# A change to a kernel

A Trainium2 kernel in raw Bass. Each change is traced through the code before it is run; then its result is given, and at the end why.

## The inputs

From the reference program:

~~~python
D_MODEL = 2048
BATCH = 1
SEQ = 512
DEPTH = 2
DEC_BATCH = 8
DEC_SEQ = 8
PAST_LEN = 2048
PAGE_SIZE = 128
D_A = D_MODEL // 2
HD_A = 64
N_Q_A = D_A // HD_A
N_KV_A = 4
GROUP_A = N_Q_A // N_KV_A
WINDOW = 128
D_B = D_MODEL // 2
DK_B = 128
DV_B = 128
H_B = D_B // DV_B
D_QKV_B = 2 * H_B * DK_B + H_B * DV_B
DN_CONV = 4
DN_CHUNK = 64
D_C = D_MODEL
CF_CONV = 31
N_EVEN = (DEPTH + 1) // 2
N_ODD = DEPTH // 2
D_IN_EVEN = N_Q_A * HD_A + 2 * N_KV_A * HD_A + D_A + D_QKV_B + 2 * H_B + D_B
D_IN_ODD = 3 * D_C
EPS = 1e-6
kernel_name = 'hybrid_swa_gdn_conformer_step'
_drawn_inputs = setup_inputs
def setup_inputs(seed: int = 0) -> dict:
    key = jax.random.key(seed)
    ks = jax.random.split(key, 24)
    f32 = jnp.float32
    def nrm(k, shape, scale):
        return jax.random.normal(k, shape, f32) * scale
    buf = min(WINDOW, PAST_LEN)
    dt = jnp.exp(jax.random.uniform(ks[12], (N_EVEN, H_B), f32, math.log(1e-3), math.log(1e-1)))
    return {
        'x_prompt': nrm(ks[0], (BATCH, SEQ, D_MODEL), 1.0),
        'x_sample': nrm(ks[1], (DEC_BATCH, DEC_SEQ, D_MODEL), 1.0),
        'cache_win_k': nrm(ks[2], (N_EVEN, DEC_BATCH, buf, N_KV_A, HD_A), 1.0),
        'cache_win_v': nrm(ks[3], (N_EVEN, DEC_BATCH, buf, N_KV_A, HD_A), 1.0),
        'state_dn': nrm(ks[4], (N_EVEN, DEC_BATCH, H_B, DK_B, DV_B), 0.1),
        'state_dn_conv': nrm(ks[5], (N_EVEN, DEC_BATCH, DN_CONV - 1, D_QKV_B), 1.0),
        'state_cf_conv': nrm(ks[6], (N_ODD, DEC_BATCH, CF_CONV - 1, D_C), 1.0),
        'norm_gain': 1.0 + nrm(ks[7], (DEPTH, D_MODEL), 0.02),
        'w_in_even': nrm(ks[8], (N_EVEN, D_MODEL, D_IN_EVEN), D_MODEL ** -0.5),
        'w_out_even': nrm(ks[9], (N_EVEN, D_A + D_B, D_MODEL), (D_A + D_B) ** -0.5),
        'attn_sinks': nrm(ks[10], (N_EVEN, N_Q_A), 0.5),
        'dn_conv_w': nrm(ks[11], (N_EVEN, DN_CONV, D_QKV_B), DN_CONV ** -0.5),
        'dn_a_log': jnp.log(jax.random.uniform(ks[13], (N_EVEN, H_B), f32, 1.0, 16.0)),
        'dn_dt_bias': dt + jnp.log(-jnp.expm1(-dt)),
        'dn_norm_gain': 1.0 + nrm(ks[14], (N_EVEN, DV_B), 0.02),
        'w_in_odd': nrm(ks[15], (N_ODD, D_MODEL, D_IN_ODD), D_MODEL ** -0.5),
        'w_out_odd': nrm(ks[16], (N_ODD, D_C, D_MODEL), D_C ** -0.5),
        'cf_conv_w': nrm(ks[17], (N_ODD, CF_CONV, D_C), CF_CONV ** -0.5),
        'cf_conv_b': nrm(ks[18], (N_ODD, D_C), 0.02),
        'cf_ln_gain': 1.0 + nrm(ks[19], (N_ODD, D_C), 0.02),
        'cf_ln_bias': nrm(ks[20], (N_ODD, D_C), 0.02),
        'final_norm_gain': 1.0 + nrm(ks[21], (D_MODEL,), 0.02),
    }
def setup_inputs(seed=0):
    import zlib
    import numpy as np
    out = dict(_drawn_inputs(seed))
    spreads = {}
    factors = {'attn_sinks': 32.622,
     'dn_norm_gain': 7.064,
     'cf_conv_b': 4.439,
     'cf_ln_gain': 31.198,
     'cf_ln_bias': 30.246,
     'final_norm_gain': 7.609}
    for name, (base, spread) in spreads.items():
        noise = np.random.default_rng([zlib.crc32(name.encode()), seed]).standard_normal(out[name].shape)
        drawn = base * np.exp(spread * noise) if base else spread * noise
        out[name] = jnp.asarray(drawn.astype(out[name].dtype))
    for name, factor in factors.items():
        out[name] = (out[name] * factor).astype(out[name].dtype)
    return out
~~~

## The kernel

This version passes the check below. Parts that the changes do not touch are left out, as marked.

~~~python
from contextlib import ExitStack
import numpy as np
import concourse.bass as bass
from concourse import mybir
F32 = mybir.dt.float32
F32R = mybir.dt.float32r
ALU = mybir.AluOpType
ACT = mybir.ActivationFunctionType
AX_X = mybir.AxisListType.X
P = 128
D = 2048
KT = D // P
NB, NT = 8, 8
SEQ = 512
NC = SEQ // P
NS = NB * NT
HP, HS = SEQ // 2, NS // 2
# ... lines 18 to 24 left out
LEVELS, FIRST = 7, 3
BLOCK = 1 << FIRST
HP2 = P // 2
# ... lines 28 to 36 left out
C_LVL = C_CAU + 256
C_BLK = C_LVL + (LEVELS - FIRST) * 128
C_TRIS = C_BLK + 256 + BLOCK
# ... lines 40 to 43 left out
C_AB = C_SEQ4 + NB // 2
C_BLKS, C_BLKM = C_AB + 16, C_AB + 80
# ... lines 46 to 69 left out
LV = range(FIRST, LEVELS)
PE_HEAD = (["kv_tok", "gram"] + [f"{s}{i}" for i in LV for s in ("a", "x")]
           + ["u0", "so0"] + [f"{s}{c}" for c in range(1, NC) for s in ("s", "u", "so")] + ["o_chan"])
IN_BLOCKS = range(FIRST, 5)
assert LEVELS == 7
DVE_HEAD = (["dmask", "ssum", "vs", "Mt", "attn", "kg", "qsum", "mc", "solve", "Xt", "X"]
            + [n for i in LV for n in [f"X{i}"] + [f"T{i}"] * (i in IN_BLOCKS)]
            + ["vp0", "S0", "o0"] + [f"{s}{c}" for c in range(1, NC) for s in ("r", "vp", "S", "o")]
            + ["on", "y"])
ACT_HEAD = ["ksq", "qsq", "decay"] + [f"A{i}" for i in LV] + [f"q{c}" for c in range(1, NC)] + ["osq"]
# ... lines 80 to 108 left out
ACT_PLAN |= {PE_AT[f"s{c}"]: [f"q{c}"] for c in range(1, NC)} | {29: ["osq"]}
DVE_PLAN = {2: ["dmask", "ssum"], 3: ["vs", "Mt", "attn", "kg", "qsum"], 5: ["mc", "solve", "Xt", "X"]}
DVE_PLAN |= {PE_AT[f"x{i}"]: [f"X{i}"] + [f"T{i}"] * (i in IN_BLOCKS) for i in LV} | {PE_AT["u0"]: ["vp0"], PE_AT["so0"]: ["S0", "o0"]}
for _c in range(1, NC):
# ... lines 113 to 137 left out
POOL_PLAN |= {PE_AT[f"a{l - 2}"] + 1: [f"L{l}"] for l in range(5, LEVELS)} | {28: ["qnrm"], 29: ["f1", "f2", "f3", "f4", "f5"]}
# ... lines 139 to 158 left out
def hybrid_step(nc, x, wt, w_ab, const, param, dn_prev, state_in, k_cache, v_cache, cf_prev,
# ... lines 160 to 162 left out
    with ExitStack() as ctx:
# ... lines 164 to 176 left out
        arena = sb("arena", [P, 12076])
        acc = ctx.enter_context(nc.psum_tensor("acc", [P, 2, 2, 512], F32))
        gp = ctx.enter_context(nc.psum_tensor("gp", [P, 4, 512], F32))
# ... lines 180 to 183 left out
        def halves(ap):
            return ap.rearrange("p (a c) -> p a c", a=2)
        def half_blocks(ap, level, half):
            return ap.rearrange("p (n a b) -> p n a b", a=2, b=1 << level)[:, :, half, :]
        def bank4(lo, n=1):
            return gp[:, lo:lo + n, :].rearrange("p b (c t) -> p (b c) t", t=P)
        o = 0
        def cut(n, *dims):
            nonlocal o
            a = arena[:, o:o + n]
            o += n
            assert o <= 11500, o
            return a
        conv_in = cut(3 + SEQ + NB * (3 + NT) + 1)
        cin_p = conv_in[:, 0:3 + SEQ]
        cin_s = conv_in[:, 3 + SEQ:3 + SEQ + NB * (3 + NT)].rearrange("p (b t) -> p b t", b=NB)
        kqv0 = cut(3 * SEQ).rearrange("p (s t) -> p s t", s=3)
        conv_y = cut(SEQ + NS)
        conv_t = cut(SEQ + NS)
        kqv1 = cut(3 * SEQ).rearrange("p (s t) -> p s t", s=3)
        kqv = [kqv0, kqv1]
        kg = cut(SEQ).rearrange("p (c t) -> p c t", t=P)
# ... lines 206 to 212 stand in the diff
        dnc = cut(3 * H * 27).rearrange("p (n s t) -> p n s t", s=9, t=3)
        samp = cut(H * 3 * NS).rearrange("p (s h t) -> p s h t", h=H, s=3)
        gates = cut(H * 35).rearrange("p (h k c) -> p h k c", h=H, k=7)
        KG, KNG, KEG, KNEG, KEK, KEL, KBETA = range(7)
        fa = full[:, 0:8, :].rearrange("p k t -> p (k t)")
        dec = fa[:, 0:512].rearrange("p (c t) -> p c t", t=P)
        mt = fa[:, 512:1024].rearrange("p (c t) -> p c t", t=P)
        mtl = [fa[:, 1024 + 512 * i:1536 + 512 * i].rearrange("p (c t) -> p c t", t=P) for i in range(2)]
        g_row = fa[:, 2048:2560].rearrange("p (c t) -> p c t", t=P)
        g_turned = arena[0:H, 10364:10876]
        x_d, a1_d = (fa[:, 2560 + 256 * i:2816 + 256 * i].rearrange("p (c t) -> p c t", t=HP2) for i in range(2))
# ... lines 224 to 229 stand in the diff
        hs = small[:, 0:35].rearrange("p (k c) -> p k c", k=7)
        cw = [small[:, 40:52], small[:, 52:64]]
        ssum, nrm, rn = small[:, 64:72], small[:, 72:80], small[:, 80:88]
        bp, bn = small[:, 88:92], small[:, 92:96]
        osum, f_a, f_b = small[:, 96:100], small[:, 100:104], small[:, 104:108]
        mhalf = small[:, 108:124]
        dng = small[:, 124:125]
        ea = small[:, 128:136]
        lg, lb = small[:, 136:152], small[:, 152:168]
        sm4 = small[:, 168:464]
        cb = 0
        def tiny(n):
            nonlocal cb
            cb += n
            assert cb <= 296
            return sm4[:, cb - n:cb]
        nmax, esum, esink, dsink = ([tiny(4), tiny(4)] for _ in range(4))
        amax, nmax_s, esum_s, amax_s, dsink_s = tiny(4), tiny(8), tiny(8), tiny(8), tiny(8)
        sos, rn_s, bn_s, bp_s, fa_s, fb_s = (tiny(PAIRS) for _ in range(6))
        nrm_s, sum_s, ssum_s = (tiny(2 * PAIRS) for _ in range(3))
        gst = tiny(PAIRS * 7).rearrange("p (g k) -> p g k", g=PAIRS)
        egl_s = tiny(64).rearrange("p (h b) -> p h b", h=H)
# ... lines 252 to 273 left out
        dve_t, act_t, pool_t = Tally(sem("dve_order")), Tally(sem("act_order")), Tally(sem("pool_order"))
# ... lines 275 to 278 left out
        prev_put, last_taken = sem("prev_put"), sem("last_taken")
# ... lines 280 to 286 left out
        gated, halved = sem("gated"), sem("halved")
# ... lines 288 to 312 left out
        v_tok = arena[:, 2304:3328].rearrange("p (c r d) -> p c r d", c=NC, r=2)
# ... lines 314 to 332 left out
        z_h, mc_h, row_h, prod_h = (arena[:, 10364 + 32 * i:10396 + 32 * i].rearrange("p (c t) -> p c t", t=BLOCK)
                                    for i in range(4))
        z_s, mc_s, row_s, prod_s = (arena[:, 3840 + 32 * i:3872 + 32 * i].rearrange("p (g t) -> p g t", t=BLOCK)
# ... lines 336 to 349 left out
        gmask = arena[0:NS, 6936:7000].rearrange("p (h b) -> p h b", h=H)
# ... lines 351 to 362 left out
        c_odd = arena[:, o + 8 * TOK + 4 * SEQ:o + 8 * TOK + 4 * SEQ + NS]
# ... lines 364 to 368 left out
        HALF_CHUNKS = (range(0, 3), range(3, 6))
        LAST_NORM_CHUNKS = [0, P, LAST_SPLIT - P, LAST_SPLIT, TOK - P]
        LAST_CHUNKS = (range(0, 3), range(3, 5))
        r6_half = [arena[:, i * TOK:i * TOK + 3 * P].rearrange("p (c t) -> p c t", t=P) for i in (5, 4)]
        HALF_ROOTS = [r6_half[0][:, c, :] for c in range(3)] + [r6_half[1][:, c, :] for c in range(3)]
# ... lines 374 to 377 left out
        def token_half(a):
            return slice(a * HALF, (a + 1) * HALF)
        def part(a, last):
            return (slice(0, LAST_SPLIT), slice(LAST_SPLIT, TOK))[a] if last else token_half(a)
# ... lines 382 to 388 left out
        def _(sp):
# ... lines 390 to 463 left out
            for a, first, step in ((0, 0, 1), (1, 1, 2)):
                for k in range(first, KT, step):
                    sp.wait_ge(scaled, SCALED_END + KT * a + k + 1)
                    sp.dma_start(y[k][:, part(a, True)], full[:, k, part(a, True)]).then_inc(fin_stored, 16)
# ... lines 468 to 470 left out
        def _(pe):
            def proj(m, s, e, frees_act=False):
# ... lines 473 to 477 left out
                for k in (2 * e, 2 * e + 1):
                    wk = slice(k * P, (k + 1) * P)
# ... lines 480 to 490 left out
            def first_tile(n, turn):
# ... lines 492 to 495 left out
                for step in range(KT + LOW_LAG[turn]):
                    for low, pos in ((False, step), (True, step - LOW_LAG[turn])):
# ... lines 498 to 500 left out
                        wk = slice(k * P, (k + 1) * P)
# ... lines 502 to 515 left out
            def channel_sums(source, start, stop, chunks=range(6), sums=gp[:, 3, :], last=False):
                for c in chunks:
                    lo = (LAST_NORM_CHUNKS if last else NORM_CHUNKS)[c]
                    ins = pe.matmul(sums[:, c:c + 1], source[:, lo:lo + P], one_col, start=(start and c == chunks[0]),
                                    stop=(stop and c == chunks[-1]))
                return ins
            def spread_roots(norm, chunks=range(6)):
                pe.wait_ge(root_wide, norm + 1)
                last = norm >= NORM_END
                for c in chunks:
                    a = int(c >= 3)
                    lo = (LAST_NORM_CHUNKS if last else NORM_CHUNKS)[c] - part(a, last).start
                    wide = r6_wide[:, c, :] if len(chunks) == 6 else HALF_ROOTS[c]
                    ins = pe.matmul(gp[:, a, lo:lo + P], wide, ident,
                                    start=True, stop=True)
                ins.then_inc(root_out, 1)
            def half_sums(turn, a):
                pe.wait_ge(sq_summed, SUM_BASE[turn] + KT - 1 + a)
                last = turn == 3
                chunks = (LAST_CHUNKS if last else HALF_CHUNKS)[a]
                channel_sums(ssq, True, False, chunks, last=last)
                pe.wait_ge(sq_done, SQ_BASE[turn] + KT + 2 * a)
                channel_sums(sqb[1], False, True, chunks, last=last).then_inc(norm_sum, 1)
            def half_tile(n, a, between=()):
                m, s = n // 2, n % 2
                for k in range(KT):
# ... lines 542 to 545 left out
                    wk = slice(k * P, (k + 1) * P)
                    for j, (w, x_) in enumerate(((w_hi, act_hi), (w_hi, act_lo), (w_lo, act_hi))):
                        ins = pe.matmul(acc[:, s, a, 0:part_width(a, n >= N_OUT1)], w[:, s, wk],
                                        x_[:, k, part(a, n >= N_OUT1)],
# ... lines 550 to 557 left out
            def half_part(turn, n, a, low, between=()):
                m, s = n // 2, n % 2
                for k in range(KT):
                    wk = slice(k * P, (k + 1) * P)
# ... lines 562 to 579 left out
            def gate_columns(q):
# ... lines 581 to 583 left out
                for a in range(2):
                    for g in range(4):
                        k = 4 * q + g
                        rows = slice(32 * g, 32 * g + 32)
# ... lines 588 to 591 left out
            def start_tile():
                lag = LOW_LAG[0]
                for step in range(KT + lag):
                    if step < KT:
                        k = step
                        wk = slice(k * P, (k + 1) * P)
# ... lines 598 to 607 left out
                    if k >= 0:
                        wk = slice(k * P, (k + 1) * P)
# ... lines 610 to 626 left out
            def gates_by_token():
                pe.wait_ge(ab_out, 1)
                pe.wait_ge(cst_in, 16)
                for c in range(NC):
                    pe.matmul(gp[:, 0, 16 * c:16 * c + 16], ab_t[:, c * P:(c + 1) * P], ab_sel, start=True, stop=True)
                for i in range(2):
                    ins = pe.matmul(gp[i * NS:(i + 1) * NS, 0, 64:80], ab_t[:, SEQ:SEQ + NS], ab_sel, start=True, stop=True)
                ins.then_inc(prep_pe, 1)
            def gate_sums():
                pe.wait_ge(prep, 2)
                gk = gates[:, :, KG, 0:4]
                gks = gates[0:NS, :, KG, 4]
                pe.matmul(gp[:, 1, 80:144], ones[0:NS, :], gmask.rearrange("p h b -> p (h b)"), start=True, stop=True)
                for c in range(NC):
# ... lines 641 to 643 left out
                for i in range(2):
                    rows = slice(i * NS, (i + 1) * NS)
                    pe.matmul(gp[rows, 1, 64:72], cst[0:NS, C_TRIS:C_TRIS + NS], gks, start=True, stop=True)
                    ins = pe.matmul(gp[rows, 1, 72:80], cst[0:NS, C_ONES:C_ONES + NS], gks, start=True, stop=True)
                ins.then_inc(prep_pe, 1)
            def head_step(it, kb, name):
                kt, qt, vt = kqv[kb][:, 0, :], kqv[kb][:, 1, :], kqv[kb][:, 2, :]
                ck = lambda c: slice(c * P, (c + 1) * P)
                cd = lambda c: slice(c * HP2, (c + 1) * HP2)
                if name == "kv_tok":
                    pe.wait_ge(conv_silu, 3 * it + 3)
                    if not (isinstance(it, int) and it == 0):
                        pe.wait_ge(dve_h.sem, dve_h.at("y", it - 1))
                    else:
                        pe.wait_ge(prep, 4)
                    for c in range(NC):
                        pe.transpose(gp[:, 0, ck(c)], kt[:, ck(c)], ident)
                    for c in range(NC):
                        pe.transpose(gp[:, 1, ck(c)], vt[:, ck(c)], ident)
                    for c in range(NC):
                        ins = pe.transpose(gp[:, 3, ck(c)], qt[:, ck(c)], ident)
                elif name == "gram":
                    pe.wait_ge(act_h.sem, act_h.at("qsq", it))
                    for c in range(NC):
                        ins = pe.matmul(gp[:, 2 + c // 2, (c % 2) * 256:(c % 2) * 256 + 256], kt[:, ck(c)],
                                        kqv[kb][:, 0:2, ck(c)], start=True, stop=True)
                elif name[0] == "a":
                    l = int(name[1])
# ... lines 672 to 680 stand in the diff
                elif name[0] == "x":
                    l = int(name[1])
                    pe.wait_ge(act_h.sem, act_h.at(f"A{l}", it))
# ... lines 684 to 702 stand in the diff
                        ins = pe.transpose(gp[:, 0, ck(c)], on[:, c, :], ident)
                elif name[0:2] == "so":
                    c = int(name[2])
                    pe.wait_ge(dve_h.sem, dve_h.at(f"vp{c}", it))
                    pe.matmul(gp[:, 3, 0:P], kg[:, c, :], vp, start=True, stop=True)
                    ins = pe.matmul(gp[:, 0, 0:P], attn[:, c, :], vp, start=True, stop=True)
                elif name[0] == "s":
                    c = int(name[1])
                    pe.wait_ge(dve_h.sem, dve_h.at(f"o{c - 1}", it))
                    if c > 1:
                        pe.wait_ge(act_h.sem, act_h.at(f"q{c - 1}", it))
                    pe.matmul(gp[:, 0, 0:P], kt[:, ck(c)], st, start=True, stop=True)
                    ins = pe.matmul(gp[:, 1, 0:P], qt[:, ck(c)], st, start=True, stop=True)
                elif name[0] == "u":
                    c = int(name[1])
                    pe.wait_ge(dve_h.sem, dve_h.at(f"X{LEVELS - 1}" if c == 0 else f"r{c}", it))
                    ins = pe.matmul(gp[:, 2, 0:P], xt[:, c, :], vs[:, 0, :] if c == 0 else rr,
                                    start=True, stop=True)
                ins.then_inc(pe_h.sem, 1)
            def head_unit(hp, it=None, kb=0):
                for ti in range(4):
                    for e in range(8):
# ... lines 725 to 741 left out
            def samp_step(name, g=None):
                pair = lambda g: slice(2 * g, 2 * g + 2)
                col = lambda g: slice(g * P, (g + 1) * P)
                head_rows = [slice(i * NS, (i + 1) * NS) for i in range(2)]
# ... lines 746 to 757 left out
                elif name == "gcum":
# ... lines 759 to 761 left out
                    for g in range(PAIRS):
                        for rows in head_rows:
                            ins = pe.matmul(gp[rows, 0, g * NS:(g + 1) * NS], gB_s[rows, g, :],
                                            cst[rows, C_TRIS:C_TRIS + NS], start=True, stop=True)
                elif name == "st":
# ... lines 767 to 770 left out
                    for b in range(NB // 2):
                        for j in range(2):
                            for i in range(2):
                                for q in range(2):
                                    rows = slice(32 * (2 * i + q), 32 * (2 * i + q) + 32)
# ... lines 776 to 786 left out
                elif name == "ns":
# ... lines 788 to 790 left out
                    for bank in range(4):
                        rows = slice(32 * bank, 32 * bank + 32)
# ... lines 793 to 798 left out
            def values_by_token():
                pe.wait_ge(ys_done, 1)
                for r in range(2):
                    for c in range(NC):
                        ins = pe.transpose(gp[:, r, c * P:(c + 1) * P], kv[:, 2 * r + 1, blk(c):blk(c) + P], ident)
                ins.then_inc(vtok_pe, 1)
            def att_scores(u):
# ... lines 806 to 812 left out
                for j in range(2):
                    for w in range(0 if c else 1, 2):
                        for q in range(2):
                            rows = slice(64 * q, 64 * q + 64)
# ... lines 817 to 838 left out
            def sampled_attention(name):
                if name == "scores":
# ... lines 841 to 844 left out
                    for b in range(NB):
                        sc = (b // 4) * HALF + HP + (b % 4) * NT
                        for g in range(4):
                            rows = slice(64 * (g % 2), 64 * (g % 2) + 64)
# ... lines 849 to 870 left out
                elif name[0:5] == "weigh":
# ... lines 872 to 876 left out
                    cols = lambda q: slice(32 * (2 * r + q), 32 * (2 * r + q) + 32)
# ... lines 878 to 958 left out
        def _(act):
            def copy(out, in_, scale=1.0):
                return act.activation(out, in_, ACT.Copy, scale=scale)
            def split_hi(m, s, half):
# ... lines 963 to 965 left out
                hs_ = slice(half * 1024, (half + 1) * 1024)
                copy(w_hi[:, s, hs_], w_raw[:, half, :]).then_inc(whi_done, 1)
# ... lines 968 to 972 left out
            def act_split(turn, first=0, last=KT):
                for k in split_order(turn)[first:last]:
# ... lines 975 to 983 left out
                    copy(act_hi[:, k, :], full[:, k, :]).then_inc(ahi_done, 1)
            def half_split(turn, a, first, last):
                for k in range(first, last):
                    act.wait_ge(scaled, SCALED[turn] + KT * a + k + 1)
                    copy(act_hi[:, k, token_half(a)], full[:, k, token_half(a)]).then_inc(ahi_done, 1)
            def start_hi(k):
                act.wait_ge(x_in[k // 2], 16)
                copy(act_hi[:, k, :], full[:, k, :], par[:, P_G0 + k:P_G0 + k + 1]).then_inc(ahi_done, 1)
# ... lines 992 to 1002 left out
                if k > 6:
                    start_square(k - 7)
            split_hi(1, 0, 0)
            start_square(KT - 7)
            split_hi(1, 0, 1)
            for k in range(KT - 6, KT):
                start_square(k)
            act.wait_ge(gate_cols, 1)
            copy(halves(ab_t[:, 0:SEQ]), gp[:, 2:4, 0:HP])
            copy(halves(ab_t[:, SEQ:TOK]), gp[:, 2:4, HP:HALF]).then_inc(ab_copied, 1)
            def head_act(it, kb, name):
                if name in ("ksq", "qsq"):
                    act.wait_ge(pe_h.sem, pe_h.at("kv_tok", it))
                    bank, lo = (0, 0) if name == "ksq" else (3, 4)
                    for c in range(NC):
                        ins = act.activation(kq_sq[:, lo + c, :], gp[:, bank, c * P:(c + 1) * P], ACT.Square,
                                             accum_out=kqsum[:, lo + c:lo + c + 1])
                elif name == "decay":
                    act.wait_ge(pool_h.sem, pool_h.at("scalars", it))
                    act.wait_ge(dve_h.sem, dve_h.at("dmask", it))
                    for c in range(NC):
                        ins = act.activation(dec[:, c, :], dec[:, c, :], ACT.Exp, bias=hs[:, KNG, c:c + 1])
                elif name[0] == "A":
# ... lines 1026 to 1036 stand in the diff
                elif name[0] == "q":
                    c = int(name[1])
                    act.wait_ge(pe_h.sem, pe_h.at(f"s{c}", it))
                    ins = copy(qs, gp[:, 1, 0:P], hs[:, KEG, c:c + 1])
                elif name == "osq":
                    act.wait_ge(dve_h.sem, dve_h.at("o3", it))
                    for c in range(NC):
                        ins = act.activation(o_sq[:, c, :], o_tok[:, c, :], ACT.Square, accum_out=osum[:, c:c + 1])
                ins.then_inc(act_h.sem, 1)
            def conv_tanh_(hp, j):
                act.wait_ge(conv_done, 3 * hp + (j + 1))
                act.activation(conv_t, conv_y, ACT.Tanh).then_inc(conv_tanh, 1)
            def z_gate(hp):
                act.wait_ge(acc_free[0], 2 * hp + 3)
                act.wait_ge(conv_silu, 3 * hp + 3)
                act.activation(conv_t, full[:, 8 + hp, :], ACT.Tanh, scale=0.5).then_inc(z_tanh, 1)
            def head_unit(hp, it=None, kb=0, convs=True):
                for ti in range(4):
                    for e in range(8):
                        next_split(2 * hp + (1 + ti) // 2, (1 + ti) % 2, e)
                        if it is not None:
                            for name in ACT_PLAN.get(8 * ti + e, ()):
                                head_act(it, kb, name)
# ... lines 1060 to 1086 left out
            def samp_act_step(name):
# ... lines 1088 to 1096 left out
                elif name[0] == "q":
                    g = int(name[1:])
                    act.wait_ge(samp_pe, SPE[f"st{g}"])
                    ins = copy(o_s[:, g, :], gp[:, 1, 0:P], gst[:, g, KEG:KEG + 1])
# ... lines 1101 to 1115 left out
            def att_out(u):
                r, c, jj = u // 8, (u // 2) % 4, u % 2
                act.wait_ge(weighed, u + 1)
                copy(full[:, 4 * r + 2 * jj:4 * r + 2 * jj + 2, blk(c):blk(c) + P],
                     gp[:, 2, 0:256].rearrange("p (j t) -> p j t", j=2)).then_inc(attn_out, 1)
            def att_turn_out(u):
# ... lines 1122 to 1124 left out
                for w in range(0 if (u // 2) % 4 else 1, 2):
                    ins = copy(probT[:, w, :, :], bank4(2 + w))
                ins.then_inc(turned_out, 1)
            def copy_values():
# ... lines 1129 to 1132 left out
                copy(v_tok.rearrange("p c r d -> p r c d"), bank4(0, 2).rearrange("p (r c) d -> p r c d", r=2)) \
                    .then_inc(vtok_done, 1)
            for t in range(16):
                n = N_Q + t
                for e in range(8):
# ... lines 1138 to 1156 left out
                    else:
                        for name in SATT_ACT.get(slot - SATT0, ()):
# ... lines 1159 to 1168 left out
                            elif name == "turned":
                                act.wait_ge(sa_pe, SAP["turn"])
                                copy(probT_s, bank4(0, 2)).then_inc(sa_act, 1)
                            elif name[0:5] == "v_new":
# ... lines 1173 to 1178 left out
                                copy(v_new[0:NT], gp[0:NT, 0:2, :].rearrange("p k (b d) -> p (k b) d", d=P)) \
# ... lines 1180 to 1211 left out
            def post_half(n0, turn, j, a):
# ... lines 1213 to 1217 left out
                th = part(a, turn == 3)
# ... lines 1219 to 1238 left out
            def taps(j, b, part):
                act.wait_ge(acc_free[0], j + (N_VG // 2 + 2))
                for i in (range(0, 8) if part == 0 else range(8, POOL_TAPS)):
                    tap = DVE_TAPS + i
                    act.wait_ge(tap_sum, j * POOL_SUMS + (i // 2 if i < 3 else 1 + max(i - 3, 1)))
                    copy(prod[i % 3], u_p[b][:, tap:tap + SEQ],
# ... lines 1245 to 1312 left out
            for k in range(0, KT, 2):
                act.wait_ge(scaled, SCALED_END + KT + k + 1)
                act.dma_start(y[k][:, part(1, True)], full[:, k, part(1, True)]).then_inc(fin_stored, 16)
            act.wait_ge(fin_stored, 32 * KT)
        @block.vector
        def _(dve):
# ... lines 1319 to 1322 left out
            def tt(out, a, b, op):
                return dve.tensor_tensor(out, a, b, op)
# ... lines 1325 to 1330 left out
            ADD, SUB, MUL = ALU.add, ALU.subtract, ALU.mult
            def split_lo(m, s, half):
                dve.wait_ge(whi_done, 4 * m + (2 * s + half - 1))
                hs_ = slice(half * 1024, (half + 1) * 1024)
                tt(w_lo[:, s, hs_], w_raw[:, half, :], w_hi[:, s, hs_].bitcast(F32), SUB).then_inc(wlo_done, 1)
# ... lines 1336 to 1338 left out
            def act_lo_even(turn, k):
                dve.wait_ge(ahi_done, HI_BASE[turn] + split_order(turn).index(k) + 1)
                tt(act_lo[:, k, :], full[:, k, :], act_hi[:, k, :].bitcast(F32), SUB).then_inc(alo_even, 1)
# ... lines 1342 to 1355 left out
            def half_scale(gain, a, k):
                last = gain == P_GF
                dst = full[:, k, part(a, last)]
                stt(dst, dst, par[:, gain + k:gain + k + 1], gp[:, a, 0:part_width(a, last)], MUL, MUL).then_inc(scaled, 1)
            def half_lo_even(turn, a, k):
                th = token_half(a)
                dve.wait_ge(ahi_done, HI_BASE[turn] + KT * a + k + 1)
                tt(act_lo[:, k, th], full[:, k, th], act_hi[:, k, th].bitcast(F32), SUB).then_inc(alo_even, 1)
            def start_lo(k):
                dve.wait_ge(ahi_done, k + 1)
                stt(act_lo[:, k, :], full[:, k, :], par[:, P_G0 + k:P_G0 + k + 1], act_hi[:, k, :].bitcast(F32), MUL,
                    SUB).then_inc((alo_even, alo_odd)[k % 2], 1)
# ... lines 1368 to 1395 left out
            ts(lb, par[:, P_LNB:P_LNB + KT], 0.5).then_inc(halved, 1)
# ... lines 1397 to 1451 left out
            def gate_scalars():
# ... lines 1453 to 1458 left out
                tt(gmask, gates[0:NS, :, KG, 4].unsqueeze(2).to_broadcast([NS, H, NB]),
                   per_group(cst[0:NS, C_SEQ:C_SEQ + NB], H), MUL).then_inc(prep, 1)
            def gate_factors():
                dve.wait_ge(prep_pe, 2)
                gch = lambda lo: gp[:, 1, lo:lo + 32].rearrange("p (h c) -> p h c", h=H)
                for c, gc, tot in ((slice(0, 4), gch(0), gch(32)),
                                   (slice(4, 5), gp[:, 1, 64:72].unsqueeze(2), gp[:, 1, 72:80].unsqueeze(2))):
# ... lines 1466 to 1472 left out
            def gate_minus():
# ... lines 1474 to 1476 left out
                for i in range(2):
                    rows = slice(i * NS, (i + 1) * NS)
                    ins = dve.tensor_copy(gst[rows], gates[rows, i:H:2, :, 4])
                ins.then_inc(prep, 1)
            def conv_tap(hp, kb, j, tap):
# ... lines 1482 to 1487 left out
                dst_s = conv_y[:, SEQ:SEQ + NS].rearrange("p (b t) -> p b t", b=NB)
                w = cw[kb][:, 4 * j + tap:4 * j + tap + 1]
                a_, b_ = cin_p[:, tap:tap + SEQ], cin_s[:, :, tap:tap + NT]
                if tap == 0:
                    order(ts(conv_y[:, 0:SEQ], a_, w))
                    order(ts(dst_s, b_, w))
                else:
                    dve.wait_ge(dve_t.sem, dve_t.now() - 1)
                    order(stt(conv_y[:, 0:SEQ], a_, w, conv_y[:, 0:SEQ], MUL, ADD))
                    dve.wait_ge(dve_t.sem, dve_t.now() - 1)
                    ins = stt(dst_s, b_, w, dst_s, MUL, ADD)
# ... lines 1499 to 1502 left out
            def silu(hp, kb, j):
                dve.wait_ge(conv_tanh, 3 * hp + (j + 1))
                stt(kqv[kb][:, j, :], conv_t[:, 0:SEQ], 1.0, conv_y[:, 0:SEQ], ADD, MUL)
                stt(samp[:, j, hp, :], conv_t[:, SEQ:SEQ + NS], 1.0, conv_y[:, SEQ:SEQ + NS], ADD, MUL) \
# ... lines 1507 to 1510 left out
            def blocks_wide(z, cols):
                return z.unsqueeze(2).to_broadcast([z.shape[0], z.shape[1], cols // BLOCK, BLOCK])
            def blocks_mask(z, first, cols):
                m = cst[:, first:first + cols].rearrange("p (b j) -> p b j", j=BLOCK)
                return m.unsqueeze(1).to_broadcast([P, z.shape[1], cols // BLOCK, BLOCK])
            def solve_blocks(z, mc, row, prod_):
                ids_ = per_group(cst[0:z.shape[0], C_BLK + 2 * P:C_BLK + 2 * P + BLOCK], z.shape[1])
                ins = tt(z, ids_, mc, SUB)
                for i in range(BLOCK - 2, 0, -1):
                    cols = slice(i + 1, BLOCK)
                    order(ins)
                    fence()
                    order(dve.stream_shuffle(row[:, :, cols], z[:, :, cols], [BLOCK * (l // BLOCK) + i for l in range(32)]))
                    fence()
                    order(tt(prod_[:, :, cols], row[:, :, cols], per_row(mc[:, :, i], BLOCK - 1 - i), MUL))
                    fence()
                    ins = tt(z[:, :, cols], z[:, :, cols], prod_[:, :, cols], SUB)
                return ins
            def head_dve(it, kb, name):
# ... lines 1530 to 1540 left out
                    ins = ts(ssum[:, 0:4], kqsum[:, 0:4], EPS, None, ADD)
                elif name == "qsum":
                    dve.wait_ge(act_h.sem, act_h.at("qsq", it))
                    ins = ts(ssum[:, 4:8], kqsum[:, 4:8], EPS, None, ADD)
                elif name == "vs":
                    dve.wait_ge(pool_h.sem, pool_h.at("rn", it))
                    ins = tt(vs, bank4(1), per_row(rn[:, 0:4], P), MUL)
                elif name == "Mt":
                    pe_at("gram")
                    dve.wait_ge(act_h.sem, act_h.at("decay", it))
                    dve.wait_ge(pool_h.sem, pool_h.at("bp", it))
                    for c in range(NC):
                        ins = stt(mt[:, c, :], gp[:, 2 + c // 2, (c % 2) * 256:(c % 2) * 256 + P], bp[:, c:c + 1],
                                  dec[:, c, :], MUL, MUL)
                elif name == "attn":
                    qk = gp[:, 2:4, :].rearrange("p b (c s t) -> p (b c) s t", s=2, t=P)[:, :, 1, :]
                    ins = tt(attn, qk, dec, MUL)
                elif name == "mc":
                    dve.wait_ge(pool_h.sem, pool_h.at("B", it))
                    ins = dve.tensor_reduce(mc_h, mtl[0].rearrange("p c (b j) -> p c j b", j=BLOCK), AX_X, ADD)
                elif name == "solve":
                    dve.wait_ge(dve_h.sem, dve_h.at("mc", it))
# ... lines 1563 to 1596 stand in the diff
                    ins = ts(vp, gp[:, 2, 0:P], bp[:, c:c + 1])
                elif name[0] == "S":
                    c = int(name[1])
                    pe_at(f"so{c}")
                    if c == 0:
                        if not (isinstance(it, int) and it == 0):
                            dve.wait_ge(state_out, 16 * it)
                        ins = dve.tensor_copy(st, gp[:, 3, 0:P])
                    else:
                        ins = stt(st, st, col(KEL, c), gp[:, 3, 0:P], MUL, ADD)
                elif name[0] == "o" and name != "on":
                    c = int(name[1])
                    if c == 0:
                        ins = dve.tensor_copy(o_tok[:, 0, :], gp[:, 0, 0:P])
                    else:
                        dve.wait_ge(act_h.sem, act_h.at(f"q{c}", it))
                        ins = tt(o_tok[:, c, :], gp[:, 0, 0:P], qs, ADD)
                elif name[0] == "r":
                    c = int(name[1])
                    pe_at(f"s{c}")
                    ins = stt(rr, gp[:, 0, 0:P], col(KNEG, c), vs[:, c, :], MUL, ADD)
                elif name == "on":
# ... lines 1619 to 1658 left out
            def samp_dve_step(name):
# ... lines 1660 to 1662 left out
                wide = lambda s_: by_pair(2)[:, :, s_ * NS:(s_ + 1) * NS]
# ... lines 1664 to 1672 left out
                elif name == "dmask":
                    pe_at("gcum")
                    ins = tt(dec_s, gp[:, 0, 0:PAIRS * NS].rearrange("p (g t) -> p g t", g=PAIRS),
                             per_group(cst[:, C_NEGS:C_NEGS + NS], PAIRS), ADD)
                elif name == "dmask2":
                    own("dmask")
                    ins = tt(dec_s, dec_s, per_row(gst[:, :, KNG], NS), ADD)
                elif name == "Mt":
                    dve.wait_ge(samp_act, SA["decay"])
                    ins = tt(mt_s, wide(0), dec_s, MUL)
                elif name == "Mtb":
                    own("Mt")
                    dve.wait_ge(samp_pool, SP_["bp"])
                    ins = tt(mt_s, mt_s, per_row(bp_s, NS), MUL)
                elif name == "attn":
                    ins = tt(attn_s, wide(1), dec_s, MUL)
                elif name == "mc":
                    dve.wait_ge(samp_pool, SP_["B"])
                    ins = dve.tensor_reduce(mc_s, mtb_s.rearrange("p g (b j) -> p g j b", j=BLOCK), AX_X, ADD)
# ... lines 1692 to 1694 left out
                elif name == "Xt":
                    own("solve")
                    ins = tt(xt_s.rearrange("p g (b j) -> p g b j", j=BLOCK), blocks_wide(z_s, NS),
                             blocks_mask(z_s, C_BLKM, NS), MUL)
# ... lines 1699 to 1725 left out
            def samp_out():
                dve.wait_ge(samp_pe, SPE["o_chan"])
                for a_ in range(2):
                    dst = full[:, 8:16, a_ * HALF + HP:(a_ + 1) * HALF]
                    ins = stt(dst, gp[:, 2, :].rearrange("p (h a c) -> p h a c", h=H, a=2)[:, :, a_, :], dng, dst,
                              MUL, MUL)
                ins.then_inc(ys_done, 1)
            def att_bias(u):
# ... lines 1734 to 1749 left out
                tt(dsink[u % 2], sink, amax, SUB).then_inc(biased, 1)
# ... lines 1751 to 1768 left out
            def samp_att(name):
# ... lines 1770 to 1794 left out
                else:
                    r = int(name[3])
                    dve.wait_ge(sa_pe, SAP[f"weigh{r}"])
                    for a_ in range(2):
                        ins = dve.tensor_copy(full[:, 4 * r:4 * r + 4, a_ * HALF + HP:(a_ + 1) * HALF],
                                              gp[:, 2, 0:256].rearrange("p (j a c) -> p j a c", j=4, a=2)[:, :, a_, :])
                    ins.then_inc(sa_dve, 1)
            def gate_samples(first, last):
                for a_ in range(2):
                    dst = full[:, first:last, a_ * HALF + HP:(a_ + 1) * HALF]
                    ins = stt(dst, zs_samp[:, first:last, a_, :], 0.5, dst, MUL, MUL)
# ... lines 1806 to 1869 left out
            def add_half(n0, turn, j, a):
                n, th = n0 + j, part(a, turn == 3)
# ... lines 1872 to 1909 left out
            c_s = gp[:, 1, 0:NS].rearrange("p (b t) -> p b t", b=NB)
            c_o = gp[:, 2, 0:NS].rearrange("p (b t) -> p b t", b=NB)
# ... lines 1912 to 1941 left out
            def combine(j, b):
# ... lines 1943 to 1947 left out
                stt(halves(full[:, j, :])[:, :, HP:HALF], halves(gp[:, 1, 0:NS]), cfb[:, j, :], halves(c_odd),
# ... lines 1949 to 1984 left out
            for t in range(1, KT + 1):
# ... lines 1986 to 1998 left out
                if t == 3:
# ... lines 2000 to 2003 left out
                    for k in range(KT):
                        tt(halves(full[:, k, :]), halves(full[:, k, :]), mean_ps, SUB).then_inc(centred, 1)
# ... lines 2006 to 2037 left out
        def _(pool):
# ... lines 2039 to 2042 left out
            def tt(out, a, b, op=ALU.mult):
                return pool.tensor_tensor(out, a, b, op)
            def copy(out, a):
                one = ones[0:a.shape[0], 0:1]
                for _ in a.shape[2:]:
                    one = one.unsqueeze(2)
                return tt(out, a, one.to_broadcast(list(a.shape)))
# ... lines 2050 to 2058 left out
            def inverse_root(norm, cols=slice(0, 6)):
# ... lines 2060 to 2066 left out
            def sum_half(turn, a):
                th = part(a, turn == 3)
# ... lines 2069 to 2074 left out
            pool.wait_ge(halved, 1)
# ... lines 2076 to 2078 left out
            def put_prev(hp, kb, j):
                if not (isinstance(hp, int) and hp == 0 and j == 0):
                    pool.wait_ge(conv_done, 3 * hp + j)
                if j == 0:
                    copy(cw[kb], dnw[:, hp, :])
                copy(cin_s[:, :, 0:3], dnc[:, 3 * hp + j, 1:9, :]).then_inc(prev_put, 1)
# ... lines 2085 to 2087 left out
            def take_last(hp, j):
# ... lines 2089 to 2091 left out
                copy(dnc[:, 3 * hp + j, 0, :], cin_p[:, SEQ:SEQ + 3])
                copy(dnc[:, 3 * hp + j, 1:9, :], cin_s[:, :, NT:NT + 3]).then_inc(last_taken, 1)
            def head_pool(it, name):
                own = lambda n: pool.wait_ge(pool_h.sem, pool_h.at(n, it))
                dv = lambda n: pool.wait_ge(dve_h.sem, dve_h.at(n, it))
                if name == "scalars":
                    if isinstance(it, int) and it == 0:
                        pool.wait_ge(prep, 4)
                    else:
                        pool.wait_ge(dve_h.sem, dve_h.at(f"o{NC - 1}", it - 1))
                    ins = copy(hs, gates[:, it])
# ... lines 2103 to 2116 left out
                elif name == "B":
                    dv("Mt")
                    ins = tt(mtl[0], mt, per_group(cst[:, C_BLK:C_BLK + P], 4))
                elif name[0] == "L":
# ... lines 2121 to 2125 left out
                    ins = tt(mtl[l % 2], mt, per_group(cst[:, lo:lo + P], 4))
# ... lines 2127 to 2143 left out
            def head_unit(hp, it=None, kb=0, convs=True):
                for ti in range(4):
                    for e in range(8):
                        if it is not None:
# ... lines 2148 to 2152 left out
                            if 8 * ti + e == 29:
                                pool.wait_ge(dve_h.sem, dve_h.at(f"S{NC - 1}", it))
# ... lines 2155 to 2173 left out
            def samp_pool_step(name):
                own = lambda n: pool.wait_ge(samp_pool, SP_[n])
                if name == "gB":
                    pool.wait_ge(dve_h.sem, dve_h.at("y", H - 1))
                    ins = copy(gB_s, per_row(gst[:, :, KG], NS))
# ... lines 2179 to 2192 left out
                elif name == "B":
                    pool.wait_ge(samp_dve, SD["Mtb"])
                    ins = tt(mtb_s, mt_s, per_group(cst[:, C_BLKS:C_BLKS + NS], PAIRS))
                elif name[0:2] == "kz":
# ... lines 2197 to 2200 left out
                    for i in range(2):
                        own_columns = kz[i].rearrange("p x (b c) -> p x b c", b=NB // 2)[:, :, :, 0:NT]
                        for j in range(2):
                            ins = copy(own_columns[:, 2 * j:2 * j + 2],
# ... lines 2205 to 2238 left out
            pool.dma_start(win_v, v_tok[:, NC - 1].rearrange("p r d -> p (r d)")).then_inc(out_small, 16)
            pool.wait_ge(kc_in, 16)
            for r in range(2):
                pool.dma_start(win_k[r], kv[:, 2 * r, blk(NC - 1):blk(NC - 1) + P]).then_inc(out_small, 16)
                pool.dma_start(swk_out[r, :, :, 0:W - NT], kc[:, r, :, NT:W]).then_inc(out_small, 16)
                for a_ in range(2):
                    pool.dma_start(swk_out[r, :, 4 * a_:4 * a_ + 4, W - NT:W],
                                   kv[:, 2 * r, a_ * HALF + HP:(a_ + 1) * HALF].rearrange("p (b t) -> p b t", t=NT)) \
# ... lines 2247 to 2251 left out
            for r in range(2):
                for a_ in range(2):
                    copy(q_samp[:, r, 4 * a_:4 * a_ + 4, :].rearrange("p b (g t) -> p g b t", g=4),
                                     full[:, 4 * r:4 * r + 4, a_ * HALF + HP:(a_ + 1) * HALF]
# ... lines 2256 to 2260 left out
            def out_section(turn):
# ... lines 2262 to 2280 left out
                inverse_root(NORM_VG if turn == 1 else NORM_END, slice(0, 3))
# ... lines 2282 to 2286 left out
                inverse_root(NORM_VG + 1 if turn == 1 else NORM_END + 1, slice(3, 6 if turn == 1 else 5))
# ... lines 2288 to 2335 left out
def _constants():
# ... lines 2337 to 2343 left out
    for l in range(FIRST, LEVELS):
        b = 1 << l
        c[:, C_LVL + (l - FIRST) * P:C_LVL + (l - FIRST + 1) * P] = (i // (2 * b) == j // (2 * b)) & (j // b % 2 == 0) & (i // b % 2 == 1)
    block = i // BLOCK == j // BLOCK
    c[:, C_BLK:C_BLK + P] = block & (i > j)
    c[:, C_BLK + P:C_BLK + 2 * P] = block
    c[:, C_BLK + 2 * P:C_TRIS] = np.arange(BLOCK)[None, :] == j % BLOCK
    i, j = i[:, :NS], j[:NS]
    same = i // NT == j // NT
    for rows in (slice(0, NS), slice(NS, P)):
        c[rows, C_TRIS:C_TRIS + NS] = same & (j <= i)
        c[rows, C_ONES:C_ONES + NS] = same
        c[rows, C_NEGS:C_NEGS + NS] = np.where(same & (j <= i), 0, NEG)
        c[rows, C_SEQ:C_SEQ + NB] = j // NT == np.arange(NB)[None, :]
        c[rows, C_SEQ4:C_SEQ4 + NB // 2] = j // NT % (NB // 2) == np.arange(NB // 2)[None, :]
        c[rows, C_BLKS:C_BLKS + NS] = (i // BLOCK == j // BLOCK) & (i > j)
        c[rows, C_BLKM:C_BLKM + NS] = i // BLOCK == j // BLOCK
# ... lines 2361 to 2442 left out
~~~

## The check

Each version is built for the chip and then run in the instruction-level simulator with its race detector on. The run must end, and the outputs must be finite and agree with the reference within bounds. A version can fail by a data race, a semaphore race, a deadlock, NaN or inf, wrong values, a read of memory that it has not written, or a refusal by the build. The simulator fills memory that was never written with NaN and refuses most reads of bytes that still belong to an earlier tile. The race detector takes semaphore waits and drains, with what follows from them, as order. Queue order serves between TensorE's matmuls and transposes, except in the row-tile case below; on another engine it does not order a compute instruction's write after an earlier compute instruction's read, whatever the distance. It also counts as data races, when nothing orders them, two engines on one PSUM bank and 32-partition quadrant, reads included; two matmuls from different row tiles of one tiling mode into one bank and quadrant; and two Pool instructions in which different Q7 cores both read or both write the same 16 partitions, the cores being counted from each operand's start partition. A wait on an engine's compute instruction covers its earlier compute instructions. Most reads of SBUF or PSUM bytes last written under another tensor's name are refused, padding included.

## Change 1, to the kernel above

~~~diff
--- before.py
+++ after.py
@@ -206,7 +206,7 @@
         vs = cut(SEQ).rearrange("p (c t) -> p c t", t=P)
         attn = cut(SEQ).rearrange("p (c t) -> p c t", t=P)
         o_tok = cut(SEQ).rearrange("p (c t) -> p c t", t=P)
-        a1 = cut(SEQ).rearrange("p (c t) -> p c t", t=P)
+        xt_d = cut(SEQ)[:, 0:SEQ // 2].rearrange("p (c t) -> p c t", t=HP2)
         st = cut(P)
         rr, vp, qs = cut(P), cut(P), cut(P)
         head_top = o
@@ -224,6 +224,9 @@
         xt = fa[:, 3072:3584].rearrange("p (c t) -> p c t", t=P)
         lower, upper = slice(0, HP2), slice(HP2, P)
         diagonal = (lower, upper)
+        straight, crossed = slice(0, NC // 2), slice(NC // 2, NC)
+        def turned_home(half, c):
+            return half if c < NC // 2 else diagonal[half == lower]
         kq_sq = fa[:, 3584:4608].rearrange("p (c t) -> p c t", t=P)
         o_sq = fa[:, 4096:4608].rearrange("p (c t) -> p c t", t=P)
         on = fa[:, 3584:4096].rearrange("p (c t) -> p c t", t=P)
@@ -672,9 +675,10 @@
                     pe.wait_ge(pool_h.sem, pool_h.at(f"L{l}", it))
                     pe.wait_ge(dve_h.sem, dve_h.at("X" if l == FIRST else f"X{l - 1}", it))
                     if l < LEVELS - 1:
-                        for c in range(NC):
+                        for c in (0, 2, 1, 3):
                             for h_ in diagonal:
-                                ins = pe.matmul(gp[h_, 1, cd(c)], mtl[l % 2][:, c, h_], x_d[:, c, :], start=True, stop=True)
+                                ins = pe.matmul(gp[turned_home(h_, c), c // 2, cd(c % 2)], mtl[l % 2][h_, c, h_], x_d[h_, c, :],
+                                                start=True, stop=True)
                     else:
                         for c, out in ((0, upper), (2, lower), (1, upper), (3, lower)):
                             ins = pe.matmul(gp[out, 1, cd(c)], mtl[l % 2][:, c, upper], x_d[:, c, :], start=True, stop=True)
@@ -684,19 +688,18 @@
                     if l > FIRST:
                         pe.wait_ge(dve_h.sem, dve_h.at(f"T{l - 1}" if l - 1 in IN_BLOCKS else f"X{l - 1}", it))
                     if l < LEVELS - 1:
-                        for c in range(NC):
+                        for c in (0, 2, 1, 3):
                             for h_ in diagonal:
-                                a_ = a1_d[:, c, :] if l in IN_BLOCKS else a1[:, c, h_]
-                                ins = pe.matmul(half_blocks(gp[h_, 2, cd(c)], l, 0), xt[:, c, h_], half_blocks(a_, l, 0),
-                                                start=True, stop=True)
+                                r_ = turned_home(h_, c)
+                                ins = pe.matmul(half_blocks(gp[h_, 2 + c // 2, cd(c % 2)], l, 0), xt_d[r_, c, :],
+                                                half_blocks(a1_d[r_, c, :], l, 0), start=True, stop=True)
                         if l not in IN_BLOCKS:
                             for c in range(NC):
-                                for h_ in diagonal:
-                                    ins = pe.matmul(half_blocks(gp[h_, 3, cd(c)], l, 1), a1[:, c, h_],
-                                                    half_blocks(xt[:, c, h_], l, 1), start=True, stop=True)
+                                for r_ in diagonal:
+                                    ins = pe.matmul(gp[r_, 2, cd(4 + c)], a1_d[r_, c, :], xt_d[r_, c, :], start=True, stop=True)
                     else:
                         for c, out in ((0, lower), (2, upper), (1, lower), (3, upper)):
-                            ins = pe.matmul(gp[out, 3, cd(c)], a1_d[:, c, :], xt[:, c, upper], start=True, stop=True)
+                            ins = pe.matmul(gp[out, 3, cd(c)], a1_d[upper, c, :], xt[upper, c, upper], start=True, stop=True)
                 elif name == "o_chan":
                     pe.wait_ge(dve_h.sem, dve_h.at("on", it))
                     for c in range(NC):
@@ -1026,11 +1029,8 @@
                     l = int(name[1])
                     act.wait_ge(pe_h.sem, pe_h.at(f"a{l}", it))
                     a_ = gp[:, 1, 0:NC * HP2].rearrange("p (c t) -> p c t", t=HP2)
-                    if l in IN_BLOCKS:
-                        ins = copy(a1_d, a_)
-                    elif l < LEVELS - 1:
-                        for h_ in diagonal:
-                            ins = copy(a1[h_, :, h_], a_[h_])
+                    if l < LEVELS - 1:
+                        ins = copy(a1_d.rearrange("p (b c) t -> p b (c t)", b=2), gp[:, 0:2, 0:P])
                     else:
                         copy(a1_d[upper, 0:2], a_[upper, 0:2])
                         ins = copy(a1_d[upper, 2:NC], a_[lower, 2:NC])
@@ -1563,34 +1563,39 @@
                     ins = solve_blocks(z_h, mc_h, row_h, prod_h)
                 elif name == "Xt":
                     dve.wait_ge(dve_h.sem, dve_h.at("solve", it))
-                    ins = tt(xt.rearrange("p c (b j) -> p c b j", j=BLOCK), blocks_wide(z_h, P),
-                             blocks_mask(z_h, C_BLK + P, P), MUL)
+                    wide = xt_d.rearrange("p c (b j) -> p c b j", j=BLOCK)
+                    for h_, chunks in ((slice(0, P), straight), (lower, crossed), (upper, crossed)):
+                        z = z_h[h_, chunks]
+                        ins = tt(wide[h_ if chunks == straight else diagonal[h_ == lower], chunks], blocks_wide(z, HP2),
+                                 blocks_mask(z, C_BLKM, NS)[h_], MUL)
                 elif name == "X":
                     if isinstance(it, int) and it == 0:
-                        for h_, other in (diagonal, diagonal[::-1]):
-                            dve.memset(a1[h_, :, other], 0.0)
+                        dve.memset(xt[upper, :, lower], 0.0)
                     dve.wait_ge(dve_h.sem, dve_h.at("Xt", it))
-                    for h_ in diagonal:
-                        ins = dve.transpose(x_d[h_], xt[h_, :, h_])
+                    dve.transpose(x_d[:, straight], xt_d[:, straight])
+                    for h_, r_ in (diagonal, diagonal[::-1]):
+                        ins = dve.transpose(x_d[h_, crossed], xt_d[r_, crossed])
                 elif name[0] == "X":
                     l = int(name[1])
                     pe_at(f"x{l}")
                     new = lambda bank: gp[:, bank, 0:NC * HP2].rearrange("p (c t) -> p c t", t=HP2)
                     if l < LEVELS - 1:
-                        part = half_blocks(x_d.rearrange("p c t -> p (c t)"), l, 0)
-                        ins = tt(part, part, half_blocks(gp[:, 2, 0:NC * HP2], l, 0), SUB)
+                        halved = lambda ap: ap.rearrange("p s (n a b) -> p s n a b", a=2, b=1 << l)[:, :, :, 0, :]
+                        part = halved(x_d.rearrange("p (s c) t -> p s (c t)", s=2))
+                        ins = tt(part, part, halved(gp[:, 2:4, 0:P]), SUB)
                         if l not in IN_BLOCKS:
-                            b_ = 1 << l
+                            new_t = gp[:, 2, NC * HP2:2 * NC * HP2].rearrange("p (c t) -> p c t", t=HP2)
                             for h_ in diagonal:
-                                part = xt[h_, :, h_][:, :, b_:2 * b_]
-                                ins = tt(part, part, new(3)[h_, :, b_:2 * b_], SUB)
+                                for chunks, r_ in ((straight, h_), (crossed, diagonal[h_ == lower])):
+                                    ins = tt(xt[h_, chunks, h_], xt_d[r_, chunks], new_t[r_, chunks], SUB)
                     else:
                         ts(xt[lower, 0:2, upper], new(3)[lower, 0:2], -1.0)
                         ins = ts(xt[lower, 2:NC, upper], new(3)[upper, 2:NC], -1.0)
                 elif name[0] == "T":
                     dve.wait_ge(dve_h.sem, dve_h.at(f"X{name[1]}", it))
-                    for h_ in diagonal:
-                        ins = dve.transpose(xt[h_, :, h_], x_d[h_])
+                    dve.transpose(xt_d[:, straight], x_d[:, straight])
+                    for h_, r_ in (diagonal, diagonal[::-1]):
+                        ins = dve.transpose(xt_d[r_, crossed], x_d[h_, crossed])
                 elif name[0:2] == "vp":
                     c = int(name[2])
                     pe_at(f"u{c}")
~~~

### Trace

1. Hunks in order.
- Names: `a1` (512 arena columns) becomes `xt_d`, using the first 256 of the same cut.
- Helpers: `straight`, `crossed` and `turned_home` are added.
- PE `a{l}`: for l=3..5 contraction is over 64 rows, and outputs go to banks 0 and 1.
- PE `x{l}`: outputs go to banks 2 and 3. At l=5 a second product goes to bank 2, columns 256:512. At l=6 contraction is over `upper` only.
- ACT `A{l}`: one copy from banks 0:2 into `a1_d`.
- DVE `Xt`, `X`, `X{l}`, `T{l}`: they use `xt_d`. `xt[upper, :, lower]` is cleared once. `xt` diagonal blocks are written at level 5.

2. Helper values. `diagonal[half == lower]` gives `upper` for lower and `lower` for upper. So `turned_home` keeps the half for chunks 0 and 1 and swaps it for chunks 2 and 3. `for h_, r_ in (diagonal, diagonal[::-1])` yields (lower, upper), then (upper, lower), as needed.

3. Space. `cut(SEQ)` still takes 512 columns, so every later offset stands. Summing the cuts, 604+1536+576+576+1536+4·512 = 6876, so `xt_d` is arena 6876:7132. `gmask` (6936:7000) lies inside. It is read by PE in `gate_sums`, and DVE waits `prep_pe, 2` in `gate_factors` before the heads, so the first `Xt` write comes after that read.

4. `Xt`. For straight chunks, z is [128,2,8] and the output [128,2,8,8]. For crossed chunks, z is `z_h[lower, 2:4]` and the output `xt_d[upper, 2:4]`, then the reverse. The mask `C_BLKM` is filled for rows 0:64 and 64:128 alike with `i // BLOCK == j // BLOCK` over 64 columns, which is the diagonal half of the old 128-column mask. It is sliced by `[h_]`, the start partition of z, so both SBUF inputs share a quadrant as the Trainium skill's VectorE page asks. Three free dims match the old instruction. Where `cst` is loaded is left out; `C_BLK` of the same tensor was already read here.

5. `X`. After the wait on `Xt`, `x_d[:, straight]` gets the transpose of the same rows, and `x_d[lower, crossed]` that of `xt_d[upper, crossed]`. So `x_d` is in natural rows for all chunks. The VectorE transpose works in 32×32 blocks. At this point blocks are 8 wide, and after X3 and X4 they are 16 and 32 wide, so `T3` and `T4` are still exact. The output starts in another partition half than the input; the skill does not forbid this for one input, and the kernel already moves halves with `ts(xt[lower, 2:NC, upper], new(3)[upper, 2:NC], -1.0)`.

6. `a3`, row tiles. Could two row tiles meet in one bank and quadrant?
- c=0: rows lower to bank 0 lower, rows upper to bank 0 upper.
- c=2: rows lower to bank 1 upper, rows upper to bank 1 lower.
- c=1 and c=3 repeat these at columns 64:128.

Each bank and half therefore sees one row tile. Dropping the other 64 rows loses nothing: the level masks for l≤5 keep i and j in one 64-block (`i // (2 * b) == j // (2 * b)`, 2b at most 64).

7. Bank 0 is new for `a`. Could an old reader still be there? `kv_tok` puts k in bank 0 and v in bank 1. `ksq` reads bank 0; PE waited for the later `qsq` at `gram`. Any DVE read in `kg` comes before `X` in `DVE_HEAD`, and `a3` waits for `X`, as it does for `vs` on bank 1. For a4, PE already waited for `A3` in `x3`. Later, `so0` writes bank 0 after `vp0`, far past `A5`. The bank is free each time.

8. `A{l}`. Source [128,2,128] has bank b, then chunks 2b and 2b+1; destination `(b c)` matches. Rows are home rows for c<2 and swapped for c≥2, agreeing with `a1_d[r_, c, :]`. All 256 columns on all partitions were written. PE reads of `a1_d` by `x{l-1}` precede `a{l}` on PE, whose completion ACT awaits.

9. `x3`. c=0 goes from rows h to bank 2 half h. c=2, h lower, goes from rows upper to bank 3 lower; h upper goes from rows lower to bank 3 upper. Again there is one row tile per bank and half. At l=5 the extra product is `gp[r_, 2, cd(4 + c)]`, columns 256..511, rows r_ to half r_, the same tile as the other bank 2 writes. Nothing accumulates, so `start=True` clearing bits is harmless. Between levels, `x4` follows `T3`, which follows `X3`, which waits `x3`, so row tiles of different steps are ordered by semaphores. Reads of banks 2 and 3 by `Mt` and `attn` precede `X` on DVE.

10. `X3`, middle `X4`, last `X5`. `halved` gives [128,2,n,b], n=8,4,2 and b=8,16,32. PSUM columns read are exactly the half-0 blocks written; bank s and columns 0:128 match chunks 2s, 2s+1. `x_d` is natural because the output half was `h_`. One operand is in PSUM, which is legal.

11. The level-5 transpose. The old update touched half 1 only; now `xt = xt_d - a1ᵀ xt_d` in full. `a1` has nonzero entries only in rows of block 1 and columns of block 0, so the product is nonzero only in rows of block 0 and columns of block 1; elsewhere zeros are subtracted. `xt_d` comes from `T4`; `x5` waits for `T4`, and `X5` waits for `x5`, which orders the DVE read after its own write. `xt_d[r_]` and `new_t[r_]` start on the same partitions.

12. Level 6. `a6` contracts 128 rows of natural `x_d`; its bank 1 layout is unchanged. `A6` writes `a1_d[upper]` only, and `x6` reads only `a1_d[upper]` and `xt[upper, c, upper]`, the latter from `X5`, which PE awaits since 5 is not in `IN_BLOCKS`. The dropped lower rows met zeros in the old `xt[lower, c, upper]`. All `x6` outputs come from one row tile; the bank 3 tiles of `x5` are ordered through `X5`.

13. Is all of `xt` written before `u0` reads [128,128]? Diagonals by `X5`, lower/upper by `X6`, upper/lower by the memset when `it` is 0. Later heads rely on persistence: fa 3072:3584 is shared with no printed name, since `a1_d` ends at 3072 and `kq_sq` begins at 3584. The memset follows DVE's wait on `solve` in `Xt`, later than the old full write of `xt`. `u0` waits `X6`, which covers it.

14. Rewrites by the next head. `Xt` waits for its own `solve`, after all earlier DVE work, and PE's reads of `xt_d` at `x5` were awaited by `X5`. `T3` writes `xt_d` after `X3` awaited `x3`. Other uses of the old name `a1` in unprinted lines cannot be judged.

15. Weighing: no fault was found. The riskiest new access is the pairing of 64-row tiles with banks, closed by `turned_home` with `c // 2`, which leaves one row tile per bank and half. The once-cleared corner of `xt` comes next. The forecast is a pass; residual doubt is the cross-half transpose and unprinted users of the fa columns.

Verdict before the run: it passes the check (chance of passing: 83 in 100).

### Result

The version passed the check. It also gave the right result on a Trainium2 chip.

## Why change 1 passed

A near version failed with a data race:

~~~text
RaceCondition: Single-core race (core 0)
WRITE(arena) without proper synchronization with prior op WRITE(arena) which is Pool instruction #18, but this WRITE is only synchronized with Pool instructions through #16.
Prior Instruction I-23526 :  PL TensorTensor out=[dt.float32@arena_set+7674:[[12076, 128], [1, 24]]] in=[dt.float32@arena_set+523:[[12076, 128], [11, 8], [1, 3]], dt.float32@cst_set+256:[[1900, 128], [0, 8], [0, 3]]] op=AluOpType.mult  update:S[last_taken]++1
Current Instruction I-18730 : DVE Memset out=[dt.float32@arena_set+7600:[[12076, 128], [1, 80]]] mode=Const constant=0  update:S[dve_order]++1
~~~

From that version to this one (the hunks that bear on the fault; 4 others are left out):

~~~diff
--- before.py
+++ after.py
@@ -207,5 +207,5 @@
         attn = cut(SEQ).rearrange("p (c t) -> p c t", t=P)
         o_tok = cut(SEQ).rearrange("p (c t) -> p c t", t=P)
-        xt_d = cut(SEQ // 2).rearrange("p (c t) -> p c t", t=HP2)
+        xt_d = cut(SEQ)[:, 0:SEQ // 2].rearrange("p (c t) -> p c t", t=HP2)
         st = cut(P)
         rr, vp, qs = cut(P), cut(P), cut(P)
~~~

`a1` needed 512 arena columns and `xt_d` needs 256, yet `xt_d = cut(SEQ)[:, 0:SEQ // 2]` still takes 512. That keeps every later name where it was: 604+1536+576+576+1536+4·512 = 6876 is where the cut starts, `st` is at 7388, `rr` at 7516, `vp` at 7644, `qs` at 7772 and `head_top` at 7900.

The near version's `cut(SEQ // 2)` leaves the start at 6876 and moves `st` and all that follows down by 256, so `head_top` is 7644. The message bears this out. I-23526 writes 24 columns at 7674 and reads from 523 in steps of 11, which is `copy(dnc[:, 3 * hp + j, 1:9, :], cin_s[:, :, NT:NT + 3])` with `last_taken`. 7644 + 27 + 3 = 7674, so `dnc` began at 7644 and this is its second block (`hp` 0, `j` 1).

I-18730, a DVE memset, covers 7600:7680 and so overlaps it by 6 columns, while DVE had waited only through Pool #16, not #18. The memset's line is left out. It likely sits at a fixed offset, since moving together with `dnc` would keep the overlap in the passing version too. With the full cut those columns lie in `rr` and `vp`, below `dnc`, so this pair never meets. The rule is the race detector's, shown by the message: two engines' writes to one place need a wait.

The trace in hindsight. The forecast was right. Step 3 decided it: "`cut(SEQ)` still takes 512 columns, so every later offset stands". Its sum of 6876 recounts, and the message's 7674 confirms the layout from there on.

Step 15 calls the row-tile pairing the riskiest access; the reported race concerned the arena offset.

Left-out lines bear on step 4 (loading of `cst`), step 7 (reads in `kg`), step 13 (other names over those `fa` columns) and step 14 (other uses of `a1`). The pass and the right result on the chip settle the cross-half transpose, and show that no unprinted use of those columns spoils this run.

To carry over. When a buffer cut in sequence from an arena shrinks, recompute the start of every later buffer and check it against accesses at fixed offsets; keeping the old cut size leaves those orderings as they were.
